# A change to a kernel

A Trainium2 kernel in raw Bass. Each change is traced through the code before it is run; then its result is given, and at the end why.

## The inputs

From the reference program:

~~~python
D_MODEL = 1024
BATCH = 1
SEQ = 256
DEPTH = 2
CHUNK = 64
N_A_LAYERS = DEPTH // 2
N_B_LAYERS = DEPTH - N_A_LAYERS
GMLP_BLOCK = 128
GMLP_WIDTH = D_MODEL
GMLP_GROUPS = 8
GMLP_GROUP_DIM = GMLP_WIDTH // GMLP_GROUPS
N_HEADS = 16
HEAD_DIM = D_MODEL // N_HEADS
LEFT_CHUNKS = 8
BAND = (LEFT_CHUNKS + 1) * CHUNK
PAD = LEFT_CHUNKS * CHUNK
REL_CLIP = 128
REL_SIZE = 2 * REL_CLIP + 1
D_FF = ((8 * D_MODEL // 3 + 127) // 128) * 128
CONV_WIDTH = 3
EPS = 1e-6
NEG_INF = -1e30
PLE_DIM = 256
SB_HEADS = 8
SB_HEAD_DIM = 64
SB_WIDTH = SB_HEADS * SB_HEAD_DIM
RW_HEADS = 8
RW_HEAD_DIM = 64
RW_WIDTH = RW_HEADS * RW_HEAD_DIM
RW_DECAY_LORA = 64
RW_AAA_LORA = 64
RW_GATE_LORA = 160
RW_GN_EPS = 64e-5
RW_IN = 3 * RW_WIDTH + RW_DECAY_LORA + RW_AAA_LORA + RW_GATE_LORA
HYB_IN = 3 * SB_WIDTH + RW_IN
HYB_OUT = SB_WIDTH + RW_WIDTH
MLA_HEADS = 16
MLA_NOPE = 64
MLA_ROPE = 32
MLA_V = 64
MLA_Q_RANK = 384
MLA_KV_RANK = 256
MLA_DOWN = MLA_Q_RANK + MLA_KV_RANK + MLA_ROPE
def setup_inputs(seed=0):
    out = dict(first_inputs(seed))
    for name, value in second_inputs(seed + 1).items():
        if name != "x":
            out[name + "_2"] = value
    return out
def setup_inputs(seed=0):
    import zlib
    import numpy as np
    out = dict(_drawn_inputs(seed))
    spreads = {}
    factors = {'a_v_norm_g': 5.007,
     'a_b_s': 7.592,
     'kv_norm_g': 8.0,
     'b_norm_g': 8.0,
     'f_conv_b': 5.26,
     'ffn_conv_b_2': 8.0,
     'ple_gate_norm_2': 5.866,
     'rw_a0_2': 4.227,
     'rw_k_k_2': 2.999,
     'rw_ln_w_2': 3.168,
     'rw_ln_b_2': 8.0,
     'mla_q_norm_2': 8.0,
     'mla_kv_norm_2': 5.198}
    for name, (base, spread) in spreads.items():
        noise = np.random.default_rng([zlib.crc32(name.encode()), seed]).standard_normal(out[name].shape)
        drawn = base * np.exp(spread * noise) if base else spread * noise
        out[name] = __import__('jax').numpy.asarray(drawn.astype(out[name].dtype))
    for name, factor in factors.items():
        out[name] = (out[name] * factor).astype(out[name].dtype)
    return out
~~~

## The kernel

This version passes the check below. Parts that the changes do not touch are left out, as marked.

~~~python
from contextlib import ExitStack
import numpy as np
import concourse.bass as bass
from concourse import mybir
F32 = mybir.dt.float32
F32R = mybir.dt.float32r
I32 = mybir.dt.int32
ALU = mybir.AluOpType
ACT = mybir.ActivationFunctionType
AX_X = mybir.AxisListType.X
P = 128
T = 256
D = 1024
KD = D // P
FF = 2816
KF = FF // P
# ... lines 17 to 22 left out
NEG = -1e30
HCON = 6 * 128 + 6 * 64
HEADS = 16
# ... lines 26 to 29 left out
MLA_SCALE = 96 ** -0.5
# ... lines 31 to 40 left out
_VECS = [("a_norm", 8), ("a_vnorm", 8), ("kv_norm", 8), ("b_norm", 8), ("f_norm0", 8), ("f_norm1", 8),
# ... lines 42 to 46 left out
         ("q_norm", 3), ("c_norm", 2), ("fin2", 8),
         ("eps", 1), ("gn_eps", 1), ("freq", 1), ("turn", 1), ("phase", 1), ("ln256", 1)]
VC, NV = {}, 0
for _name, _n in _VECS:
    VC[_name] = NV
# ... lines 52 to 58 stand in the diff
        def sem(name):
            return ctx.enter_context(nc.semaphore(name))
        def sb(name, shape, dt=F32, where=ctx):
            return where.enter_context(nc.sbuf_tensor(name, shape, dt))
        raw = [sb(f"raw{i}", [P, CHUNK]) for i in range(RING)]
        w_hi = [sb(f"w_hi{i}", [P, CHUNK], F32R) for i in range(RING)]
        w_lo = [sb(f"w_lo{i}", [P, CHUNK], F32R) for i in range(RING)]
# ... lines 66 to 73 stand in the diff
            xA = sb("xA", [P, KD, 2, T], F32R, ph)
# ... lines 75 to 86 left out
            with ExitStack() as f:
                at_qT = sb("at_qT", [P, KD, T], where=f)
# ... lines 89 to 118 stand in the diff
                w0b = sb("w0b", [P, 512], where=f)
# ... lines 120 to 138 left out
        ps = ctx.enter_context(nc.psum_tensor("ps", [P, 8, 512], F32))
        eye, ones = eye_ones[:, 0:P], eye_ones[:, P:2 * P]
        def half(bank, h):
            return ps[:, bank, T * h:T * h + T]
        def col(name, j=0, n=1):
            return vec[:, VC[name] + j:VC[name] + j + n]
# ... lines 145 to 160 left out
        sq_made = sem("sq_made")
# ... lines 162 to 167 stand in the diff
        dve_own = sem("dve_own")
# ... lines 169 to 175 left out
        down_bank = sem("down_bank")
# ... lines 177 to 183 stand in the diff
        hy_landed, lora_landed, sbk_zeroed = sem("hy_landed"), sem("lora_landed"), sem("sbk_zeroed")
# ... lines 185 to 195 left out
            sem(n) for n in ("ch_x", "ch_xs", "ch_u", "ch_us", "ch_s", "ch_st", "ch_y")]
# ... lines 197 to 207 stand in the diff
        block = ctx.enter_context(nc.Block())
# ... lines 209 to 217 left out
        class Own:
            def __init__(self, eng, s):
                self.eng, self.s, self.n = eng, s, 0
            def mark(self, ins):
                ins.then_inc(self.s, 1)
                self.n += 1
                return self.n
            def wait(self, n=None):
                self.eng.wait_ge(self.s, self.n if n is None else n)
# ... lines 227 to 245 left out
        def _(sp):
            for c in range(RING):
                sp.dma_start(raw[c][:], stream[c]).then_inc(raw_landed[c], 16)
            with sp.Fori(1, NCH // RING) as it:
                for s in range(RING):
                    sp.wait_ge(lo_made, it * RING + (s + 1 - RING))
                    src = stream[bass.ds(it * RING + s, 1)].rearrange("a p n -> p (a n)")
                    sp.dma_start(raw[s][:], src).then_inc(raw_landed[s], 16)
# ... lines 254 to 262 stand in the diff
            nc.gpsimd.memset(wsT[64:128, :, 0:64], 0.0).then_inc(gm_masked, 1)
            pool.wait_ge(h_updated, 8)
            nc.gpsimd.memset(at_k[64:128, 0:HEADS:2, :], 0.0).then_inc(k_zeroed, 1)
# ... lines 266 to 278 stand in the diff
            pool.wait_ge(h_updated, 32)
            pool.dma_start(ml_con[:], mlc).then_inc(ml_landed, 16)
            pool.dma_start(ml_pos[:], bass.AP(pos.tensor, 0, [[0, P], [1, T]])).then_inc(ml_landed, 16)
            pool.wait_ge(h_updated, 40)
            pool.dma_start(pl_in[:], p_t[1]).then_inc(p_landed, 16)
        @block.scalar
        def _(act):
            own = Own(act, act_own)
            def split_hi(c):
# ... lines 288 to 291 left out
                nc.scalar.activation(w_hi[c.slot][:], raw[c.slot][:], ACT.Copy).then_inc(hi_made, 1)
            def square_norm(n):
                for b in range(4):
# ... lines 295 to 298 left out
                    nc.scalar.activation(xt[:, 2 * b:2 * b + 2, :], hT[:, 2 * b:2 * b + 2, :],
# ... lines 300 to 312 stand in the diff
            def ffn(f):
                c0, base, both = C0[f"up{f}"], PAIRS * f, f < 2
                goff = KF if both else 0
                def linear(acc, bank, q, off):
                    for b in range(2):
                        j = 2 * q + b if isinstance(q, int) else q * 2 + b
                        last = nc.scalar.activation(acc[:, b, :], half(bank, b), ACT.Identity,
                                                    bias=dcol(f"cb{f}", j, off),
                                                    scale=dcol(f"cw{f}", j, off + 2 * (goff + KF)))
# ... lines 322 to 359 left out
            def attention(a, pr, pt, st):
                h0, m0 = HEADS * a, KD * a
# ... lines 362 to 370 stand in the diff
                    if h >= 2:
                        act.wait_ge(mixed, h0 + h - 1)
                    nc.scalar.activation(pt[h % 2][:], ps[:, 2 + h % 2, 0:384], ACT.Copy).then_inc(turned_copied, 1)
# ... lines 374 to 386 stand in the diff
            act.dma_start(wsT[:], wst).then_inc(gm_landed, 16)
            act.dma_start(bsb[:], bass.AP(bsp.tensor, 0, [[0, P], [P, KD], [1, P]])).then_inc(gm_landed, 16)
# ... lines 389 to 393 left out
            for g in range(8):
                split_hi(Chunk(g).ahead())
                act.wait_ge(chunk_used, g + 1)
                if g < 4:
                    dst = vnat[:, :, T * g:T * g + T]
                else:
                    dst = uT[:, 2 * (g - 4):2 * (g - 4) + 2, :]
                nc.scalar.activation(dst, ps[:, g % 4, :].rearrange("p (b t) -> p b t", b=2),
                                     ACT.Gelu_apprx_tanh).then_inc(gm_evac, 1)
                if g == 4:
                    act.wait_ge(gm_sums, 1)
                    nc.scalar.activation(gm_rs[:, 0:2], gm_rs[:, 2:4], ACT.Sqrt, bias=col("eps"),
                                         scale=1.0 / D).then_inc(gm_std, 1)
# ... lines 407 to 414 left out
            for g in range(12):
                split_hi(Chunk(C0["at_k"] + g).ahead())
                act.wait_ge(chunk_used, C0["at_k"] + g + 1)
                two = ps[:, g % 4, :].rearrange("p (b t) -> p b t", b=2)
                if g < 4:
                    if g == 0:
                        act.wait_ge(k_zeroed, 2)
                    nc.scalar.activation(at_k[0:64, 4 * g:4 * g + 4:2, :], two[0:64], ACT.Copy)
                    ins = nc.scalar.activation(at_k[64:128, 4 * g + 1:4 * g + 4:2, :], two[64:128], ACT.Copy)
# ... lines 424 to 430 stand in the diff
            square_norm(N_FF1)
# ... lines 432 to 455 left out
            for g in range(14):
                split_hi(Chunk(c0 + g).ahead())
                act.wait_ge(chunk_used, c0 + g + 1)
                two = ps[:, g % 3, :].rearrange("p (b t) -> p b t", b=2)
# ... lines 460 to 525 left out
            for b in range(2):
                act.wait_ge(y_var, b + 1)
                own.mark(nc.scalar.activation(slot[14][:, 2 * b:2 * b + 2, :],
                                              ps[:, b, :].rearrange("p (b t) -> p b t", b=2), ACT.Ln,
                                              bias=col("gn_eps")))
                own.wait()
                nc.scalar.activation(slot[14][:, 2 * b:2 * b + 2, :], slot[14][:, 2 * b:2 * b + 2, :], ACT.Exp,
                                     scale=-0.5).then_inc(y_rstd, 1)
# ... lines 534 to 541 left out
            def ple(i):
# ... lines 543 to 549 left out
                for b in range(4):
                    if b < 3:
                        act.wait_ge(e_done, 3 * i + b + 1)
                    else:
                        act.wait_ge(chunk_used, c0 + 1)
                    two = ps[:, b, :].rearrange("p (b t) -> p b t", b=2)
# ... lines 556 to 562 stand in the diff
# ... lines 563 to 565 left out
                    nc.scalar.activation(pl_sg[g % 2][:], ps[:, g, :].rearrange("p (b t) -> p b t", b=2),
                                         ACT.Sigmoid).then_inc(g_on, 1)
# ... lines 568 to 573 left out
            for g in range(3):
# ... lines 575 to 577 left out
                two = ps[:, g, 0:n * T].rearrange("p (b t) -> p b t", b=n)
                nc.scalar.activation(ml_c[:, 2 * g:2 * g + n, :], two, ACT.Copy)
                nc.scalar.activation(xt[:, 2 * g:2 * g + n, :], two, ACT.Square).then_inc(c_evac, 1)
# ... lines 581 to 587 stand in the diff
                nc.scalar.activation(xB[:, k, 0, :], xt[:, k, :], ACT.Copy).then_inc(c_hi, 1)
            act.wait_ge(fold_done, 1)
            src = ps[64:128, 6, 0:T].unsqueeze(1).broadcast_to([64, HEADS // 2, T])
            nc.scalar.activation(ml_k[64:128, 0:HEADS // 2, :], src, ACT.Copy).then_inc(kr_spread, 1)
            for g in range(20):
                if g in (0, 2, 5, 8, 12, 16):
                    split_hi(Chunk(C0["ml_q"] + (0, 2, 5, 8, 12, 16).index(g)).ahead())
# ... lines 595 to 601 stand in the diff
                    t, n = divmod(g - 16, 2)
                    ins = nc.scalar.activation(ml_v[:, t, 512 * n:512 * n + 512], ps[:, g % 4, :], ACT.Copy)
                ins.then_inc(ml_evac, 1)
            attention(1, ml_pr, ml_pt, ml_st)
# ... lines 606 to 612 left out
        def _(dve):
            own = Own(dve, dve_own)
            def link(ins):
                own.mark(ins)
                own.wait()
            def split_lo(c):
# ... lines 619 to 621 left out
                nc.vector.tensor_tensor(w_lo[c.slot][:], raw[c.slot][:], w_hi[c.slot][:].bitcast(F32),
                                        ALU.subtract).then_inc(lo_made, 1)
            def only_split(name, n):
                for j in range(n):
# ... lines 626 to 644 stand in the diff
                                        ALU.add).then_inc(h_updated, 1)
# ... lines 646 to 715 left out
            def attention(a, pr, st, bias):
# ... lines 717 to 750 stand in the diff
# ... lines 751 to 771 left out
            for k in range(KD):
# ... lines 773 to 775 left out
                xk = xt[:, k, :].rearrange("p (n i) -> p n i", n=2)
                link(nc.vector.scalar_tensor_tensor(
# ... lines 778 to 793 stand in the diff
            dve.wait_ge(bias_ready, 1)
            attention(0, at_pr, at_st, lambda h, t: at_bias[:, h, P:T] if t == 0 else at_bias[:, h, :])
# ... lines 796 to 798 left out
# ... lines 799 to 805 stand in the diff
            nc.vector.tensor_scalar(om_mu[:], col("rw_mu", 0, 15), -1.0, 1.0, ALU.mult, ALU.add).then_inc(mu_ready, 1)
            root(N_HY)
            dve.wait_ge(h_updated, 20)
            scale_x(OUT_HY, xA, "at_norm0")
# ... lines 810 to 835 left out
            for g in range(14):
# ... lines 837 to 843 left out
                for b in range(2 if g < 13 else 1):
                    dst = mixed_block(2 * j + b)
# ... lines 846 to 970 left out
            def ple(i):
                n, o = (N_PL0, OUT_PL0) if i == 0 else (N_PL1, OUT_PL1)
                c0 = C0[f"pl_p{i}"]
                dve.wait_ge(p_hi, i + 1)
                nc.vector.tensor_tensor(pl_x[:, :, 1, :], pl_in[:], pl_x[:, :, 0, :].bitcast(F32),
                                        ALU.subtract).then_inc(p_lo, 1)
                root(n)
# ... lines 978 to 987 stand in the diff
                    c = Chunk(c0 + 1 + g)
                    split_lo(c.ahead())
                    dve.wait_ge(g_on, 4 * i + g + 1)
                    link(nc.vector.tensor_tensor(pl_sg[g % 2][:], pl_sg[g % 2][:], pl_e[:, 2 * g:2 * g + 2, :], ALU.mult))
                    nc.vector.tensor_tensor(hT[:, 2 * g:2 * g + 2, :], hT[:, 2 * g:2 * g + 2, :], pl_sg[g % 2][:],
                                            ALU.add).then_inc(h_updated, 1)
# ... lines 994 to 1004 left out
            link(nc.vector.tensor_scalar(ml_n, ml_ang, 1.0 / two_pi, col("turn"), ALU.mult, ALU.add))
# ... lines 1006 to 1011 left out
            nc.vector.tensor_scalar(ml_ang, ml_ang, lim, -lim, ALU.min, ALU.max).then_inc(cs_arg, 1)
            for g in range(3):
                split_lo(Chunk(C0["ml_d"] + g).ahead())
            dve.wait_ge(c_evac, 3)
            dve.wait_ge(cs_made, 1)
# ... lines 1017 to 1026 stand in the diff
                    nc.vector.tensor_tensor(xB[:, k, 1, :], xt[:, k, :], xB[:, k, 0, :].bitcast(F32),
                                            ALU.subtract).then_inc(c_lo, 1)
            dve.wait_ge(fold_done, 2)
            src = ps[64:128, 7, 0:T].unsqueeze(1).broadcast_to([64, HEADS // 2, T])
            nc.vector.tensor_copy(ml_k[64:128, HEADS // 2:HEADS, :], src).then_inc(kr_spread, 1)
            for g in range(20):
                if g in (0, 2, 5, 8, 12, 16):
                    split_lo(Chunk(C0["ml_q"] + (0, 2, 5, 8, 12, 16).index(g)).ahead())
                if g < 8:
# ... lines 1036 to 1042 stand in the diff
            root(N_FF3)
            scale_x(OUT_FF3, xA, "ff_norm1")
            ffn(3)
# ... lines 1046 to 1052 stand in the diff
            def three(out, wh, wl, xh, xl, start, stop):
# ... lines 1054 to 1060 left out
            def plain(out, lhsT, rhs, start=True, stop=True):
                return nc.tensor.matmul(out, lhsT, rhs, start=start, stop=stop, skip_group_check=True)
            def weight(c, i, n=1):
                return w_hi[c.slot][:, P * i:P * (i + n)], w_lo[c.slot][:, P * i:P * (i + n)]
            def sum_squares(n):
# ... lines 1066 to 1078 stand in the diff
                last.then_inc(chunk_used, 1)
            def natural_chunk(c, bank, x, ready=None):
# ... lines 1081 to 1095 stand in the diff
                up_used = up_conv if both else prod_made
                def pair(q, par, cu, cg, ready=None, first=False):
                    if not first:
                        pe.wait_ge(up_used, q + (base - 1))
                    wide_chunk(cu, 2 * par, xA, ready)
# ... lines 1101 to 1131 left out
            def attention(a, q, k, v, pr, pt):
                h0, m0 = HEADS * a, KD * a
                def scores(h):
                    if h >= 2:
                        pe.wait_ge(max_made, h0 + h - 1)
                    plain(ps[:, h % 2, 0:P], q(h)[:, 0:P], k(h)[:, 0:P])
                    plain(ps[:, h % 2, P:384], q(h)[:, P:T], k(h)).then_inc(scored, 1)
                def turn(h):
                    pe.wait_ge(prob_made, h0 + h + 1)
# ... lines 1141 to 1147 stand in the diff
                    m, r = h // 2, 64 * (h % 2)
                    if m >= 4 and h % 2 == 0:
                        pe.wait_ge(o_lo, m0 + m - 3)
# ... lines 1151 to 1163 stand in the diff
            pe.wait_ge(vec_landed, 32)
# ... lines 1165 to 1172 left out
            for k in range(KD):
                for t in range(2):
                    last = plain(half(4 + k // 2, k % 2)[:, P * t:P * t + P], vnat[:, t, P * k:P * k + P], wsT[:, k, :])
                if k % 2:
                    last.then_inc(gm_mixed, 1)
            project("gm_o", xB, x_ready(OUT_GATED))
            ffn(0, N_FF0, OUT_FF0)
            sum_squares(N_AT)
            for g in range(12):
                if g >= 4:
                    pe.wait_ge(qkv_evac, g - 3)
                x, o = (xB, OUT_KV) if g < 8 else (xA, OUT_Q)
# ... lines 1185 to 1193 left out
            def stick_scores(u):
                if u >= 2:
                    pe.wait_ge(arg_made, u - 1)
                for i in range(2):
                    h, bank = 2 * u + i, 4 + 2 * (u % 2) + i
# ... lines 1199 to 1201 left out
            def stick_after(u):
                pe.wait_ge(log_made, u + 1)
                for i in range(2):
                    bank = 4 + 2 * (u % 2) + i
# ... lines 1206 to 1350 left out
            def ple(i):
# ... lines 1352 to 1354 left out
                pe.wait_ge(p_lo, i + 1)
                pe.wait_ge(lo_made, c.count(1))
                for b in range(KD):
                    for k in range(2):
                        last = three(half(b // 2, b % 2), *weight(c, KD * k + b), pl_x[:, k, 0, :], pl_x[:, k, 1, :],
                                     k == 0, k == 1)
# ... lines 1361 to 1373 stand in the diff
                wide_chunk(Chunk(C0["ml_d"] + g), g, xA, x_ready(OUT_ML) if g == 0 else None)
# ... lines 1375 to 1385 stand in the diff
                for i in range(HEADS * kn):
# ... lines 1387 to 1439 left out
def _constants():
    i = np.arange(P)
    s = np.arange(64)
    eye, ones = np.eye(P), np.ones((P, P))
    after = (i[:, None] > i[None, :])
# ... lines 1445 to 1450 left out
    ot = (s[:, None] < s[None, :]) & ~dt
# ... lines 1452 to 1458 stand in the diff
def kernel(**inputs):
    import concourse.bacc as bacc
    from concourse.bass_utils import run_bass_kernel_spmd
    a = {k: np.asarray(v) for k, v in inputs.items()}
# ... lines 1463 to 1532 left out
~~~

## The check

Each version is built for the chip and then run in the instruction-level simulator with its race detector on. The run must end, and the outputs must be finite and agree with the reference within bounds. A version can fail by a data race, a semaphore race, a deadlock, NaN or inf, wrong values, a read of memory that it has not written, or a refusal by the build. The simulator fills memory that was never written with NaN and refuses most reads of bytes that still belong to an earlier tile.

## Change 1, to the kernel above

~~~diff
--- before.py
+++ after.py
@@ -52,7 +52,8 @@
     NV += _n
 OUT_GM, OUT_GATED, OUT_FF0, OUT_KV, OUT_Q, OUT_FF1, OUT_HY, OUT_FF2, OUT_PL0, OUT_ML, OUT_FF3, OUT_PL1 = range(12)
 N_GM, N_FF0, N_AT, N_FF1, N_FIN1, N_HY, N_FF2, N_PL0, N_ML, N_FF3, N_PL1, N_FIN2 = range(12)
-FINAL_XT = 8 * 13
+FINAL_XT = 8 * 12
+UNITS = ((0, 1), (1, 2), (2, 4), (4, 6), (6, 8))
 EVACS = {4: 2, 8: 2, 14: 2, 16: 2}
 def build(nc, stream, x_t, vecs, wst, bsp, rel, hyc, w0, lora, mlc, pos, p_t, out):
     with ExitStack() as ctx:
@@ -66,8 +67,9 @@
         hT = sb("hT", [P, KD, T])
         vec = sb("vec", [P, NV])
         eye_ones = sb("eye_ones", [P, 2 * P])
-        rs = sb("rs", [P, T])
-        std = sb("std", [P, T])
+        std = sb("std", [P, 2])
+        rs = sb("rs", [P, 2])
+        rs_diag = sb("rs_diag", [P, 2, P])
         xB = sb("xB", [P, KD, 2, T], F32R)
         with ExitStack() as ph:
             xt = sb("xt", [P, KD, T], where=ph)
@@ -89,30 +91,32 @@
                 at_k = sb("at_k", [P, HEADS, T], where=f)
                 at_v = sb("at_v", [P, 2, D], where=f)
                 at_bias = sb("at_bias", [P, HEADS, T], where=f)
-                at_pr = [sb(f"at_pr{i}", [P, 384], where=f) for i in range(2)]
+                at_pr = [sb(f"at_pr{i}", [P, 384], where=f) for i in range(3)]
                 at_pt = [sb(f"at_pt{i}", [P, 384], where=f) for i in range(2)]
-                at_st = sb("at_st", [P, 4, 2 * HEADS], where=f)
+                at_st = sb("at_st", [P, 3, 2 * HEADS], where=f)
             with ExitStack() as f:
                 ml_q = sb("ml_q", [P, HEADS, T], where=f)
                 ml_k = sb("ml_k", [P, HEADS, T], where=f)
                 ml_v = sb("ml_v", [P, 2, D], where=f)
                 ml_c = sb("ml_c", [P, 5, T], where=f)
-                ml_rs = sb("ml_rs", [P, 2, T], where=f)
-                ml_pr = [sb(f"ml_pr{i}", [P, 384], where=f) for i in range(2)]
+                ml_rs = sb("ml_rs", [P, 2, 4], where=f)
+                ml_pr = [sb(f"ml_pr{i}", [P, 384], where=f) for i in range(3)]
                 ml_pt = [sb(f"ml_pt{i}", [P, 384], where=f) for i in range(2)]
-                ml_st = sb("ml_st", [P, 4, 2 * HEADS], where=f)
+                ml_st = sb("ml_st", [P, 3, 2 * HEADS], where=f)
                 ml_con = sb("ml_con", [P, 384], where=f)
                 ml_cs = sb("ml_cs", [P, T], where=f)
                 ml_pos = sb("ml_pos", [P, T], I32, f)
                 ml_kr = sb("ml_kr", [P, T], where=f)
             ml_bias, ml_fold = ml_con[:, 0:256], ml_con[:, 256:384]
+            ml_diag = [t[:, 0:T].rearrange("p (a t) -> p a t", a=2) for t in ml_pt]
             ml_ang, ml_n = ml_pr[0][:, 0:T], ml_pr[1][:, 0:T]
             with ExitStack() as f:
                 pl_in = sb("pl_in", [P, 2, T], where=f)
                 pl_x = sb("pl_x", [P, 2, 2, T], F32R, f)
                 pl_e = sb("pl_e", [P, KD, T], where=f)
                 pl_sq = sb("pl_sq", [P, KD, T], where=f)
-                pl_rs = sb("pl_rs", [P, T], where=f)
+                pl_rs = sb("pl_rs", [P, 4], where=f)
+                pl_diag = sb("pl_diag", [P, 2, P], where=f)
                 pl_sg = [sb(f"pl_sg{i}", [P, 2, T], where=f) for i in range(2)]
             with ExitStack() as f:
                 hcon = sb("hcon", [P, HCON], where=f)
@@ -162,6 +166,7 @@
         ss_summed = sem("ss_summed")
         std_made = sem("std_made")
         rs_made = sem("rs_made")
+        rs_spread = sem("rs_spread")
         xt_made = sem("xt_made")
         x_hi_made = sem("x_hi_made")
         x_lo_made = sem("x_lo_made")
@@ -177,7 +182,7 @@
         gm_evac, gm_sums, gm_std, gm_scaled, gm_mixed, gm_masked = [
             sem(n) for n in ("gm_evac", "gm_sums", "gm_std", "gm_scaled", "gm_mixed", "gm_masked")]
         qkv_evac, k_zeroed, bias_ready = sem("qkv_evac"), sem("k_zeroed"), sem("bias_ready")
-        bias_landed = sem("bias_landed")
+        bias_landed, bias_negated = sem("bias_landed"), sem("bias_negated")
         scored, max_made, exp_made, prob_made, prob_turned, turned_copied, mixed = [
             sem(n) for n in ("scored", "max_made", "exp_made", "prob_made", "prob_turned", "turned_copied", "mixed")]
         o_hi, o_lo = sem("o_hi"), sem("o_lo")
@@ -197,11 +202,11 @@
         y_made, y_mean, yc_made, y_sq, y_var, y_rstd, g_proj, ro_made, ro_hi, ro_lo = [
             sem(n) for n in ("y_made", "y_mean", "yc_made", "y_sq", "y_var", "y_rstd", "g_proj", "ro_made", "ro_hi",
                              "ro_lo")]
-        p_landed, p_hi, p_lo, e_done, e_evac, e_sq, e_ss, e_std, e_made, g_on = [
-            sem(n) for n in ("p_landed", "p_hi", "p_lo", "e_done", "e_evac", "e_sq", "e_ss", "e_std", "e_made", "g_on")]
-        ml_landed, cs_arg, cs_made, c_evac, kr_made, c_sq, c_ss, c_std, c_made, c_hi, c_lo = [
-            sem(n) for n in ("ml_landed", "cs_arg", "cs_made", "c_evac", "kr_made", "c_sq", "c_ss", "c_std", "c_made",
-                             "c_hi", "c_lo")]
+        p_landed, p_hi, p_lo, e_done, e_evac, e_ss, e_std, e_rs, e_spread, g_on = [
+            sem(n) for n in ("p_landed", "p_hi", "p_lo", "e_done", "e_evac", "e_ss", "e_std", "e_rs", "e_spread", "g_on")]
+        ml_landed, cs_arg, cs_made, c_evac, kr_made, c_ss, c_std, c_rs, c_spread, c_made, c_hi, c_lo = [
+            sem(n) for n in ("ml_landed", "cs_arg", "cs_made", "c_evac", "kr_made", "c_ss", "c_std", "c_rs", "c_spread",
+                             "c_made", "c_hi", "c_lo")]
         up_done, ml_evac, ml_rope, fold_done, kr_spread = [
             sem(n) for n in ("up_done", "ml_evac", "ml_rope", "fold_done", "kr_spread")]
         stored = sem("stored")
@@ -254,9 +259,10 @@
             for c in range(NCH // RING * RING, NCH):
                 sp.wait_ge(lo_made, c + 1 - RING)
                 sp.dma_start(raw[c % RING][:], stream[c]).then_inc(raw_landed[c % RING], 16)
-            sp.wait_ge(xt_made, FINAL_XT)
-            sp.dma_start(out, xt[:]).then_inc(stored, 16)
-            sp.wait_ge(stored, 16)
+            for b in range(4):
+                sp.wait_ge(xt_made, FINAL_XT + 2 * b + 2)
+                sp.dma_start(out[:, 2 * b:2 * b + 2], xt[:, 2 * b:2 * b + 2]).then_inc(stored, 16)
+            sp.wait_ge(stored, 64)
         @block.gpsimd
         def _(pool):
             pool.wait_ge(gm_landed, 32)
@@ -266,13 +272,15 @@
             nc.gpsimd.memset(at_k[0:64, 1:HEADS:2, :], 0.0).then_inc(k_zeroed, 1)
             pool.dma_start(at_bias[:], rel).then_inc(bias_landed, 16)
             pool.wait_ge(bias_landed, 16)
-            nc.gpsimd.memset(at_bias[0:64, :, 192:256], NEG).then_inc(bias_ready, 1)
+            nc.gpsimd.tensor_scalar(at_bias[:], at_bias[:], -1.0, None, ALU.mult).then_inc(bias_negated, 1)
+            pool.wait_ge(bias_negated, 1)
+            nc.gpsimd.memset(at_bias[0:64, :, 192:256], -NEG).then_inc(bias_ready, 1)
             pool.wait_ge(h_updated, 16)
             pool.dma_start(hcon[:], hyc[:, 2 * P:]).then_inc(hy_landed, 16)
             pool.dma_start(w0b[:], bass.AP(w0.tensor, 0, [[0, P], [1, 512]])).then_inc(hy_landed, 16)
             nc.gpsimd.memset(sb_k[64:128, 0:SB_HEADS:2, :], 0.0).then_inc(sbk_zeroed, 1)
             nc.gpsimd.memset(sb_k[0:64, 1:SB_HEADS:2, :], 0.0).then_inc(sbk_zeroed, 1)
-            pool.wait_ge(x_lo_made, 4 * (OUT_HY + 1))
+            pool.wait_ge(x_lo_made, 5 * (OUT_HY + 1))
             pool.dma_start(lora_w[:], lora).then_inc(lora_landed, 16)
             pool.wait_ge(h_updated, 28)
             pool.dma_start(pl_in[:], p_t[0]).then_inc(p_landed, 16)
@@ -300,13 +308,12 @@
                                          ACT.Square).then_inc(sq_made, 1)
                 nc.scalar.preload_act_table(ACT.Sqrt)
                 act.wait_ge(ss_summed, n + 1)
-                nc.scalar.activation(std[:], half(4, 0), ACT.Sqrt, bias=col("eps"),
+                nc.scalar.activation(std[:], ps[:, 4, 0:2], ACT.Sqrt, bias=col("eps"),
                                      scale=1.0 / D).then_inc(std_made, 1)
             def round_x(o, dst):
-                for b in range(4):
-                    act.wait_ge(xt_made, 8 * o + 2 * b + 2)
-                    nc.scalar.activation(dst[:, 2 * b:2 * b + 2, 0, :], xt[:, 2 * b:2 * b + 2, :],
-                                         ACT.Copy).then_inc(x_hi_made, 1)
+                for lo, hi in UNITS:
+                    act.wait_ge(xt_made, 8 * o + hi)
+                    nc.scalar.activation(dst[:, lo:hi, 0, :], xt[:, lo:hi, :], ACT.Copy).then_inc(x_hi_made, 1)
             def only_split(name, n, start=0):
                 for j in range(start, n):
                     split_hi(Chunk(C0[name] + j).ahead())
@@ -362,9 +369,9 @@
                 def exponent(h):
                     act.wait_ge(max_made, h0 + h + 1)
                     for t, (lo, hi) in enumerate(((0, P), (P, 384))):
-                        last = nc.scalar.activation(pr[h % 2][:, lo:hi], pr[h % 2][:, lo:hi], ACT.Exp,
-                                                    bias=st[:, 1, 2 * h + t:2 * h + t + 1],
-                                                    accum_out=st[:, 2, 2 * h + t:2 * h + t + 1])
+                        last = nc.scalar.activation(pr[h % 3][:, lo:hi], pr[h % 3][:, lo:hi], ACT.Exp, scale=-1.0,
+                                                    bias=st[:, 0, 2 * h + t:2 * h + t + 1],
+                                                    accum_out=st[:, 1, 2 * h + t:2 * h + t + 1])
                     last.then_inc(exp_made, 1)
                 def copy_turned(h):
                     act.wait_ge(prob_turned, h0 + h + 1)
@@ -374,13 +381,13 @@
                 def round_o(m):
                     act.wait_ge(mixed, h0 + 2 * m + 2)
                     nc.scalar.activation(xB[:, m, 0, :], half(4 + m % 4, 0), ACT.Copy).then_inc(o_hi, 1)
-                for i in range(HEADS + 3):
+                for i in range(HEADS + 4):
                     if i < HEADS:
                         exponent(i)
-                    if 1 <= i <= HEADS:
-                        copy_turned(i - 1)
-                    if i >= 4 and i % 2 == 0:
-                        round_o(i // 2 - 2)
+                    if 2 <= i <= HEADS + 1:
+                        copy_turned(i - 2)
+                    if i >= 5 and i % 2:
+                        round_o((i - 5) // 2)
             act.dma_start(hT[:], x_t).then_inc(x_landed, 16)
             act.dma_start(vec[:], vecs).then_inc(vec_landed, 16)
             act.dma_start(eye_ones[:], hyc[:, 0:2 * P]).then_inc(vec_landed, 16)
@@ -424,7 +431,7 @@
                 elif g < 8:
                     ins = nc.scalar.activation(at_v[:, :, T * (g - 4):T * (g - 3)], two, ACT.Copy)
                 else:
-                    ins = nc.scalar.activation(at_qT[:, 2 * (g - 8):2 * (g - 8) + 2, :], two, ACT.Copy, scale=0.125)
+                    ins = nc.scalar.activation(at_qT[:, 2 * (g - 8):2 * (g - 8) + 2, :], two, ACT.Copy, scale=-0.125)
                 ins.then_inc(qkv_evac, 1)
             attention(0, at_pr, at_pt, at_st)
             only_split("at_o", 4)
@@ -556,7 +563,8 @@
                     nc.scalar.activation(pl_e[:, 2 * b:2 * b + 2, :], two, ACT.Copy)
                     nc.scalar.activation(pl_sq[:, 2 * b:2 * b + 2, :], two, ACT.Square).then_inc(e_evac, 1)
                 act.wait_ge(e_ss, i + 1)
-                nc.scalar.activation(pl_rs[:], half(5, 0), ACT.Sqrt, bias=col("eps"), scale=1.0 / D).then_inc(e_std, 1)
+                nc.scalar.activation(pl_rs[:, 0:2], ps[:, 6, 0:2], ACT.Sqrt, bias=col("eps"),
+                                     scale=1.0 / D).then_inc(e_std, 1)
                 for g in range(4):
                     c = Chunk(c0 + 1 + g)
                     split_hi(c.ahead())
@@ -581,7 +589,7 @@
             nc.scalar.preload_act_table(ACT.Sqrt)
             for j, width in enumerate((384, 256)):
                 act.wait_ge(c_ss, j + 1)
-                nc.scalar.activation(ml_rs[:, j, :], half(4 + j, 0), ACT.Sqrt, bias=col("eps"),
+                nc.scalar.activation(ml_rs[:, j, 0:2], ps[:, 4 + j, 0:2], ACT.Sqrt, bias=col("eps"),
                                      scale=1.0 / width).then_inc(c_std, 1)
             for k in range(5):
                 act.wait_ge(c_made, k + 1)
@@ -595,7 +603,7 @@
                 wait_up(act, g)
                 two = ps[:, g % 4, :].rearrange("p (b t) -> p b t", b=2)
                 if g < 8:
-                    ins = nc.scalar.activation(ml_q[0:64, 2 * g:2 * g + 2, :], two[0:64], ACT.Copy, scale=MLA_SCALE)
+                    ins = nc.scalar.activation(ml_q[0:64, 2 * g:2 * g + 2, :], two[0:64], ACT.Copy, scale=-MLA_SCALE)
                 elif g < 16:
                     ins = nc.scalar.activation(ml_k[0:64, 2 * (g - 8):2 * (g - 8) + 2, :], two[0:64], ACT.Copy)
                 else:
@@ -626,19 +634,24 @@
                     split_lo(Chunk(C0[name] + j).ahead())
             def root(n):
                 dve.wait_ge(std_made, n + 1)
-                nc.vector.reciprocal(rs[:], std[:]).then_inc(rs_made, 1)
-                dve.wait_ge(rs_made, n + 1)
-            def rest_x(o, dst, b):
-                dve.wait_ge(x_hi_made, 4 * o + b + 1)
-                nc.vector.tensor_tensor(dst[:, 2 * b:2 * b + 2, 1, :], xt[:, 2 * b:2 * b + 2, :],
-                                        dst[:, 2 * b:2 * b + 2, 0, :].bitcast(F32), ALU.subtract).then_inc(x_lo_made, 1)
+                link(nc.vector.reciprocal(rs[:], std[:]))
+                for t in range(2):
+                    last = nc.vector.tensor_scalar(rs_diag[:, t, :], eye, rs[:, t:t + 1], None, ALU.mult)
+                last.then_inc(rs_made, 1)
+                dve.wait_ge(rs_spread, n + 1)
+            def rest_x(o, dst, u):
+                lo, hi = UNITS[u]
+                dve.wait_ge(x_hi_made, 5 * o + u + 1)
+                nc.vector.tensor_tensor(dst[:, lo:hi, 1, :], xt[:, lo:hi, :], dst[:, lo:hi, 0, :].bitcast(F32),
+                                        ALU.subtract).then_inc(x_lo_made, 1)
+            rest_after = {2: 0, 3: 1, 5: 2, 7: 3}
             def scale_x(o, dst, gain):
                 for k in range(KD):
-                    nc.vector.scalar_tensor_tensor(out=xt[:, k, :], in0=hT[:, k, :], scalar=col(gain, k), in1=rs[:],
+                    nc.vector.scalar_tensor_tensor(out=xt[:, k, :], in0=hT[:, k, :], scalar=col(gain, k), in1=half(5, 0),
                                                    op0=ALU.mult, op1=ALU.mult).then_inc(xt_made, 1)
-                    if k >= 3 and k % 2:
-                        rest_x(o, dst, (k - 3) // 2)
-                rest_x(o, dst, 3)
+                    if k in rest_after:
+                        rest_x(o, dst, rest_after[k])
+                rest_x(o, dst, 4)
             def add_quarter(b, bank):
                 nc.vector.tensor_tensor(hT[:, 2 * b:2 * b + 2, :], hT[:, 2 * b:2 * b + 2, :],
                                         ps[:, bank, :].rearrange("p (b t) -> p b t", b=2),
@@ -717,34 +730,31 @@
                 h0, m0 = HEADS * a, KD * a
                 def biased_max(h):
                     dve.wait_ge(scored, h0 + h + 1)
-                    if h >= 2:
-                        dve.wait_ge(prob_turned, h0 + h - 1)
+                    if h >= 3:
+                        dve.wait_ge(prob_turned, h0 + h - 2)
                     for t, (lo, hi) in enumerate(((0, P), (P, 384))):
-                        own.mark(nc.vector.tensor_tensor_reduce(
-                            pr[h % 2][:, lo:hi], ps[:, h % 2, lo:hi], bias(h, t), 1.0, -3e38, ALU.add, ALU.max,
-                            st[:, 0, 2 * h + t:2 * h + t + 1]))
-                    own.wait()
-                    nc.vector.tensor_scalar(st[:, 1, 2 * h:2 * h + 2], st[:, 0, 2 * h:2 * h + 2], -1.0, None,
-                                            ALU.mult).then_inc(max_made, 1)
+                        last = nc.vector.tensor_tensor_reduce(
+                            pr[h % 3][:, lo:hi], ps[:, h % 2, lo:hi], bias(h, t), 1.0, 3e38, ALU.add, ALU.min,
+                            st[:, 0, 2 * h + t:2 * h + t + 1])
+                    last.then_inc(max_made, 1)
                 def normalise(h):
                     dve.wait_ge(exp_made, h0 + h + 1)
-                    link(nc.vector.reciprocal(st[:, 3, 2 * h:2 * h + 2], st[:, 2, 2 * h:2 * h + 2]))
+                    link(nc.vector.reciprocal(st[:, 2, 2 * h:2 * h + 2], st[:, 1, 2 * h:2 * h + 2]))
                     for t, (lo, hi) in enumerate(((0, P), (P, 384))):
-                        last = nc.vector.tensor_scalar(pr[h % 2][:, lo:hi], pr[h % 2][:, lo:hi],
-                                                       st[:, 3, 2 * h + t:2 * h + t + 1], None, ALU.mult)
+                        last = nc.vector.tensor_scalar(pr[h % 3][:, lo:hi], pr[h % 3][:, lo:hi],
+                                                       st[:, 2, 2 * h + t:2 * h + t + 1], None, ALU.mult)
                     last.then_inc(prob_made, 1)
                 def rest_o(m):
                     dve.wait_ge(o_hi, m0 + m + 1)
                     nc.vector.tensor_tensor(xB[:, m, 1, :], half(4 + m % 4, 0), xB[:, m, 0, :].bitcast(F32),
                                             ALU.subtract).then_inc(o_lo, 1)
-                for i in range(HEADS + 3):
+                for i in range(HEADS + 5):
                     if i < HEADS:
                         biased_max(i)
                     if 1 <= i <= HEADS:
                         normalise(i - 1)
-                    if i >= 5 and i % 2:
-                        rest_o((i - 5) // 2)
-                rest_o(KD - 1)
+                    if i >= 6 and i % 2 == 0:
+                        rest_o((i - 6) // 2)
             dve.wait_ge(vec_landed, 32)
             for c in range(AHEAD):
                 split_lo(Chunk(c))
@@ -778,16 +788,16 @@
                     out=xk, in0=half(4 + k // 2, k % 2).rearrange("p (n i) -> p n i", n=2), scalar=col("a_vnorm", k),
                     in1=bsb[:, k:k + 1, :].broadcast_to([P, 2, P]), op0=ALU.mult, op1=ALU.add))
                 nc.vector.tensor_tensor(xt[:, k, :], xt[:, k, :], uT[:, k, :], ALU.mult).then_inc(xt_made, 1)
-                if k >= 3 and k % 2:
-                    rest_x(OUT_GATED, xB, (k - 3) // 2)
-            rest_x(OUT_GATED, xB, 3)
+                if k in rest_after:
+                    rest_x(OUT_GATED, xB, rest_after[k])
+            rest_x(OUT_GATED, xB, 4)
             add_projection("gm_o")
             root(N_FF0)
             scale_x(OUT_FF0, xA, "f_norm0")
             ffn(0)
             root(N_AT)
             scale_x(OUT_KV, xB, "kv_norm")
-            dve.wait_ge(x_lo_made, 4 * OUT_Q)
+            dve.wait_ge(x_lo_made, 5 * OUT_Q)
             scale_x(OUT_Q, xA, "b_norm")
             for g in range(12):
                 split_lo(Chunk(C0["at_k"] + g).ahead())
@@ -799,7 +809,7 @@
             ffn(1)
             root(N_FIN1)
             for k in range(KD):
-                ins = nc.vector.scalar_tensor_tensor(out=hT[:, k, :], in0=hT[:, k, :], scalar=col("fin1", k), in1=rs[:],
+                ins = nc.vector.scalar_tensor_tensor(out=hT[:, k, :], in0=hT[:, k, :], scalar=col("fin1", k), in1=half(5, 0),
                                                      op0=ALU.mult, op1=ALU.mult)
                 if k % 2:
                     ins.then_inc(h_updated, 1)
@@ -978,10 +988,14 @@
                 scale_x(o, xA, f"pl_gnorm{i}")
                 split_lo(Chunk(c0).ahead())
                 dve.wait_ge(e_std, i + 1)
-                link(nc.vector.reciprocal(pl_rs[:], pl_rs[:]))
+                link(nc.vector.reciprocal(pl_rs[:, 2:4], pl_rs[:, 0:2]))
+                for t in range(2):
+                    last = nc.vector.tensor_scalar(pl_diag[:, t, :], eye, pl_rs[:, 2 + t:3 + t], None, ALU.mult)
+                last.then_inc(e_rs, 1)
+                dve.wait_ge(e_spread, i + 1)
                 for k in range(KD):
                     own.mark(nc.vector.scalar_tensor_tensor(out=pl_e[:, k, :], in0=pl_e[:, k, :],
-                                                            scalar=col(f"pl_norm{i}", k), in1=pl_rs[:], op0=ALU.mult,
+                                                            scalar=col(f"pl_norm{i}", k), in1=half(7, 0), op0=ALU.mult,
                                                             op1=ALU.mult))
                 own.wait()
                 for g in range(4):
@@ -1017,10 +1031,15 @@
             nc.vector.tensor_tensor(ml_kr[64:128, :], half(2, 1)[64:128], ml_cs[64:128, :], ALU.mult).then_inc(kr_made, 1)
             for j in range(2):
                 dve.wait_ge(c_std, j + 1)
-                link(nc.vector.reciprocal(ml_rs[:, j, :], ml_rs[:, j, :]))
+                link(nc.vector.reciprocal(ml_rs[:, j, 2:4], ml_rs[:, j, 0:2]))
+                for t in range(2):
+                    last = nc.vector.tensor_scalar(ml_diag[j][:, t, :], eye, ml_rs[:, j, 2 + t:3 + t], None, ALU.mult)
+                last.then_inc(c_rs, 1)
+            for j in range(2):
+                dve.wait_ge(c_spread, j + 1)
                 for k in ((0, 1, 2), (3, 4))[j]:
                     gain = col("q_norm", k) if j == 0 else col("c_norm", k - 3)
-                    nc.vector.scalar_tensor_tensor(out=xt[:, k, :], in0=ml_c[:, k, :], scalar=gain, in1=ml_rs[:, j, :],
+                    nc.vector.scalar_tensor_tensor(out=xt[:, k, :], in0=ml_c[:, k, :], scalar=gain, in1=half(4 + j, 0),
                                                    op0=ALU.mult, op1=ALU.mult).then_inc(c_made, 1)
                 for k in ((0, 1, 2), (3, 4))[j]:
                     dve.wait_ge(c_hi, k + 1)
@@ -1036,7 +1055,7 @@
                     wait_up(dve, g)
                     nc.vector.scalar_tensor_tensor(
                         out=ml_q[64:128, 2 * g:2 * g + 2, :], in0=ps[64:128, g % 4, :].rearrange("p (b t) -> p b t", b=2),
-                        scalar=MLA_SCALE, in1=ml_cs[64:128, :].unsqueeze(1).broadcast_to([64, 2, T]), op0=ALU.mult,
+                        scalar=-MLA_SCALE, in1=ml_cs[64:128, :].unsqueeze(1).broadcast_to([64, 2, T]), op0=ALU.mult,
                         op1=ALU.mult).then_inc(ml_rope, 1)
             attention(1, ml_pr, ml_st, lambda h, t: ml_bias[:, P:T] if t == 0 else ml_bias[:, 0:T])
             add_projection("ml_o")
@@ -1046,7 +1065,7 @@
             ple(1)
             root(N_FIN2)
             for k in range(KD):
-                nc.vector.scalar_tensor_tensor(out=xt[:, k, :], in0=hT[:, k, :], scalar=col("fin2", k), in1=rs[:],
+                nc.vector.scalar_tensor_tensor(out=xt[:, k, :], in0=hT[:, k, :], scalar=col("fin2", k), in1=half(5, 0),
                                                op0=ALU.mult, op1=ALU.mult).then_inc(xt_made, 1)
         @block.tensor
         def _(pe):
@@ -1066,13 +1085,25 @@
                 for b in range(4):
                     pe.wait_ge(sq_made, 4 * n + b + 1)
                     for k in (2 * b, 2 * b + 1):
-                        last = plain(half(4, 0), ones, xt[:, k, :], start=k == 0, stop=k == KD - 1)
+                        for t in range(2):
+                            last = plain(ps[:, 4, t:t + 1], xt[:, k, P * t:P * t + P], ones[:, 0:1], k == 0 and t == 0,
+                                         k == KD - 1)
                 last.then_inc(ss_summed, 1)
+                pe.wait_ge(rs_made, n + 1)
+                plain(half(5, 0), ones, rs_diag[:].rearrange("p a t -> p (a t)")).then_inc(rs_spread, 1)
             def wide_chunk(c, bank, x, ready=None):
                 pe.wait_ge(lo_made, c.count(1))
                 for k in range(KD):
                     if ready is not None:
-                        ready(k)
+                        ready(k, x_hi_made)
+                        for part in range(2):
+                            for b in range(2):
+                                plain(half(bank, b), weight(c, 2 * k + b)[part], x[:, k, 0, :],
+                                      k == 0 and b == 0 and part == 0, False)
+                        ready(k, x_lo_made)
+                        for b in range(2):
+                            last = plain(half(bank, b), weight(c, 2 * k + b)[0], x[:, k, 1, :], False, k == KD - 1)
+                        continue
                     for b in range(2):
                         last = three(half(bank, b), *weight(c, 2 * k + b), x[:, k, 0, :], x[:, k, 1, :],
                                      k == 0 and b == 0, k == KD - 1)
@@ -1081,15 +1112,16 @@
                 pe.wait_ge(lo_made, c.count(1))
                 for k in range(KD):
                     if ready is not None:
-                        ready(k)
+                        ready(k, x_lo_made)
                     for t in range(2):
                         last = three_natural(half(bank, t), x[:, k, 0, P * t:P * t + P], x[:, k, 1, P * t:P * t + P],
                                              *weight(c, 2 * k, 2), k == 0 and t == 0, k == KD - 1)
                 last.then_inc(chunk_used, 1)
             def x_ready(o):
-                def ready(k):
-                    if k % 2 == 0:
-                        pe.wait_ge(x_lo_made, 4 * o + k // 2 + 1)
+                def ready(k, made):
+                    for u, (lo, _) in enumerate(UNITS):
+                        if lo == k:
+                            pe.wait_ge(made, 5 * o + u + 1)
                 return ready
             def ffn(f, n, o):
                 c0, base, both = C0[f"up{f}"], PAIRS * f, f < 2
@@ -1141,7 +1173,7 @@
                     if h >= 2:
                         pe.wait_ge(turned_copied, h0 + h - 1)
                     for i in range(3):
-                        last = nc.tensor.transpose(ps[:, 2 + h % 2, P * i:P * i + P], pr[h % 2][:, P * i:P * i + P], eye)
+                        last = nc.tensor.transpose(ps[:, 2 + h % 2, P * i:P * i + P], pr[h % 3][:, P * i:P * i + P], eye)
                     last.then_inc(prob_turned, 1)
                 def mix(h):
                     pe.wait_ge(turned_copied, h0 + h + 1)
@@ -1151,13 +1183,13 @@
                     out = half(4 + m % 4, 0)[r:r + 64]
                     plain(out, v[:, 0, 64 * h:64 * h + 64], pt[h % 2][:, 0:T], stop=False)
                     plain(out[:, P:T], v[:, 1, 64 * h:64 * h + 64], pt[h % 2][:, T:384], start=False).then_inc(mixed, 1)
-                for i in range(HEADS + 2):
+                for i in range(HEADS + 3):
                     if i < HEADS:
                         scores(i)
-                    if 1 <= i <= HEADS:
-                        turn(i - 1)
-                    if i >= 2:
-                        mix(i - 2)
+                    if 2 <= i <= HEADS + 1:
+                        turn(i - 2)
+                    if i >= 3:
+                        mix(i - 3)
             def project(name, x, ready):
                 for g in range(4):
                     wide_chunk(Chunk(C0[name] + g), 4 + g, x, ready if g == 0 else None)
@@ -1361,13 +1393,19 @@
                     if b % 2 and b < KD - 1:
                         last.then_inc(e_done, 1)
                 last.then_inc(chunk_used, 1)
-                for b in range(4):
-                    pe.wait_ge(e_evac, 4 * i + b + 1)
-                    for k in (2 * b, 2 * b + 1):
-                        last = plain(half(5, 0), ones, pl_sq[:, k, :], k == 0, k == KD - 1)
-                last.then_inc(e_ss, 1)
                 for g in range(4):
+                    pe.wait_ge(e_evac, 4 * i + g + 1)
                     wide_chunk(Chunk(C0[f"pl_g{i}"] + g), g, xA, x_ready(o) if g == 0 else None)
+                    if g == 0:
+                        pe.wait_ge(e_evac, 4 * i + 4)
+                        for k in range(KD):
+                            for t in range(2):
+                                last = plain(ps[:, 6, t:t + 1], pl_sq[:, k, P * t:P * t + P], ones[:, 0:1],
+                                             k == 0 and t == 0, k == KD - 1)
+                        last.then_inc(e_ss, 1)
+                    elif g == 1:
+                        pe.wait_ge(e_rs, i + 1)
+                        plain(half(7, 0), ones, pl_diag[:].rearrange("p a t -> p (a t)")).then_inc(e_spread, 1)
             ple(0)
             sum_squares(N_ML)
             for g in range(3):
@@ -1375,11 +1413,16 @@
             for j, ks in enumerate(((0, 1, 2), (3, 4))):
                 for k in ks:
                     pe.wait_ge(c_evac, k // 2 + 1)
-                    last = plain(half(4 + j, 0), ones, xt[:, k, :], k == ks[0], k == ks[-1])
+                    for t in range(2):
+                        last = plain(ps[:, 4 + j, t:t + 1], xt[:, k, P * t:P * t + P], ones[:, 0:1],
+                                     k == ks[0] and t == 0, k == ks[-1])
                 last.then_inc(c_ss, 1)
             pe.wait_ge(kr_made, 1)
             for bank in (6, 7):
                 plain(ps[:, bank, 0:T], ml_fold[64:128, :], ml_kr[64:128, :]).then_inc(fold_done, 1)
+            for j in range(2):
+                pe.wait_ge(c_rs, j + 1)
+                plain(half(4 + j, 0), ones, ml_pt[j][:, 0:T]).then_inc(c_spread, 1)
             group = 0
             pe.wait_ge(c_evac, 3)
             for kn, name, k0 in ((3, "ml_q", 0), (2, "ml_k", 3)):
@@ -1452,7 +1495,7 @@
     strict, incl = s[:, None] < s[None, :], s[:, None] <= s[None, :]
     small = [np.concatenate([m, m], 0) for m in (d, dt, ot, strict, incl, np.eye(64))]
     hyc = np.concatenate([eye, ones, after, tri, head, head / 64.0, cum, cum_x] + small, 1)
-    causal = np.where(i[None, :] <= i[:, None], 0.0, NEG)
+    causal = np.where(i[None, :] <= i[:, None], 0.0, -NEG)
     fold = (i[:, None] >= 64) & (i[:, None] % 32 == i[None, :] % 32)
     mlc = np.concatenate([np.zeros((P, P)), causal, fold], 1)
     return np.ascontiguousarray(hyc, np.float32), np.ascontiguousarray(mlc, np.float32)
~~~

### Trace

1. The hunks in order.
- `FINAL_XT` goes from 104 to 96; `UNITS` is new.
- `std`, `rs` shrink to [P,2]; `rs_diag` is new.
- `at_pr`, `ml_pr` get three buffers; `*_st` three rows; `ml_rs` [P,2,4]; `ml_diag` views `ml_pt`; `pl_rs` [P,4]; `pl_diag` is new.
- Semaphores added: `rs_spread`, `bias_negated`, `e_rs`, `e_spread`, `c_rs`, `c_spread`; removed: `e_sq`, `e_made`, `c_sq`.
- SP: four stores waiting on `xt_made`; `stored` 64.
- Pool: negates `at_bias`, memset `-NEG`; `x_lo_made` count times 5.
- ACT: Sqrt reads bank 4 columns 0:2; `round_x` in five units; Exp with `scale=-1.0`; loop skew; negated q scales; ple Sqrt from bank 6; `ml_rs` from banks 4, 5.
- DVE: `root` builds `rs_diag`; `rest_x` by units; normalisers read `half(5,0)`, `half(7,0)`, `half(4+j,0)`; min-reduce; loop skew.
- PE: column sums; spread matmuls into banks 5, 7, 4+j; `wide_chunk` splits hi and lo waits; loop skew; ple reordered.
- Constants: `causal` sign flipped.

2. `FINAL_XT`. The OUT_ list has twelve names, each worth 8 increments of `xt_made`, giving 96 before the final norm. The final loop adds 8, reaching the old 104. Store b waits for 98, 100, 102, 104 and covers k = 2b, 2b+1. `sp.wait_ge(stored, 64)` is the full count of four DMAs, so no partial value is waited on.

3. Unit counts. `round_x` waits `8*o + hi` = 1, 2, 4, 6, 8 and increments five times. `rest_x(u)` comes after k = 2, 3, 5, 7, 7 and reads `xt` up to hi = 1, 2, 4, 6, 8. Each is ordered through `x_hi_made`, which followed `xt_made`. PE waits at k = 0, 1, 2, 4, 6 for `5*o+u+1`. `5 * OUT_Q` = 20 is the end of OUT_KV (o=3). `5 * (OUT_HY + 1)` = 35 is the end of o=6. Counts agree. Other waits on `x_lo_made` would stand in left-out lines.

4. Column sums. `plain(ps[:, 4, t:t + 1], xt[...], ones[:, 0:1], k == 0 and t == 0, ...)` starts only on the first matmul. The Trainium skill, "PSUM — Partial Sum Buffer", states that the first flag clears the bank's bits and that a later group on disjoint columns overwrites at its first write. Column 1 at k=0 therefore overwrites, then accumulates. The spread `ones.T @ rs_diag` gives out[m, 128t+i] = rs[i,t], the factor of token 128t+i.

5. Norm chain. `ss_summed` → Sqrt → `std_made` → reciprocal, `link` → diag → `rs_made` → PE → `rs_spread` → DVE. No cycle. Is bank 5 free at the spread? DVE increments `rs_made` after its `add_quarter` reads, and ACT's earlier reads precede its Sqrt. Is bank 5 written while DVE reads it?
- `sum_squares(n+1)` needs `sq_made`, which follows updates of `hT` made later on DVE.
- At N_AT both `scale_x` calls read `half(5,0)` while PE writes banks `g % 4`. Bank 5 is next written in `mix` for m=1, after `prob_made`.
- ffn up pairs use `2 * par` and neighbours, banks 0 to 3 on ACT's evidence. The down part is left out.
- N_ML writes bank 5 (j=1) after `c_evac`, which follows chunks that waited for all of `x_lo_made`.
- `gm` chunks use `g % 4`.
Each operand has one PSUM input, which is legal on DVE.

6. Attention signs. Scores are negated, bias negated, masked entries +1e30. pr = -(s+b), st0 = min = -max. Exp computes exp(-pr + st0) = exp(s+b-max); masked entries give exp(-1e30) = 0. Both MLA halves of q carry `-MLA_SCALE`, and `causal` is flipped. On Pool, `bias_negated` orders the negation before the memset, and `bias_ready` releases DVE.

7. Attention schedule. PE trip i: scores(i), turn(i-2), mix(i-3). ACT: exponent(i), copy_turned(i-2), round_o. DVE: biased_max(i), normalise(i-1), rest_o.
- biased_max(3) writes `pr[0]` after `prob_turned ≥ 1`, turn(0) at PE trip 2, which needs normalise(0) at DVE trip 1. Met.
- copy_turned(2) at ACT trip 4 needs `mixed ≥ 1`, mix(0) at PE trip 3, which needs copy_turned(0) at trip 2. Met.
- mix(8), PE trip 11, needs `o_lo ≥ 1`, rest_o(0) at DVE trip 6, after round_o(0) at ACT trip 5, after mix(1) at PE trip 4. Met.
- Last: mix(15) at i=18, round_o(7) at i=19, rest_o(7) at i=20. All ranges reach these.
- scores(h) rewrites bank h%2 after `max_made ≥ h-1`, now on the last reduce of h-2.
`max_made` rides on the reduce whose accumulator output is `st[:,0]`, so Exp's bias read follows it.

8. ple. PE trip g waits `e_evac ≥ 4i+g+1` before writing bank g, which ACT evacuated. After g=0 it waits for all four and sums into bank 6. ACT evacuates four banks, then waits `e_ss`. Does PE's chunk g=0 need something behind that wait? It needs `lo_made` for chunk c0+1, split ahead by `AHEAD`, and the x units. Chunk g=1 needs c0+2 split before `e_spread`. ACT's next `split_hi` comes after the Sqrt and needs no spread. DVE's next `split_lo` sits in the g loop, after `dve.wait_ge(e_spread, i + 1)`. Before that, DVE splits `Chunk(c0).ahead()`, chunk c0+AHEAD. PE chunk c0+2 precedes `e_spread`, so AHEAD ≥ 2 is required. `AHEAD` is defined in left-out lines.

9. ple banks 6, 7. Bank 6 was last read by `add_quarter` on DVE, before `scale_x`, whose units PE awaited. Bank 7 is read after `e_spread` and rewritten only by the MLA fold, after `kr_made` from DVE. `pl_diag` is rewritten in ple(1) long after the spread, ordered through `e_std`.

10. MLA compress. ACT reads bank 4 (j=0) while PE writes bank 5. The spread into bank 4+j waits `c_rs ≥ j+1`, behind `c_std`, behind the Sqrt read. DVE reads bank 4 after `c_spread ≥ 1` while PE writes bank 5. ACT's wait for `c_made` and DVE's for `c_hi` interleave without a cycle. `ml_diag[j]` writes columns 0:256 of `ml_pt[j]` under that name before PE reads `ml_pt[j][:, 0:T]`. Its region aliases earlier phases, whose readers precede through the `hT` chain. copy_turned later rewrites `ml_pt` after `prob_turned`, which PE raises after the spread. The waits of the up-projection matmuls and their banks are left out; ACT shows `g % 4`.

11. `wide_chunk`. Hi matmuls read `x[:, k, 0, :]` after `x_hi_made`, lo after `x_lo_made`. One start flag; b=1 overwrites at its first write. Terms are hi·hi, lo·hi, hi·lo. A writer earlier by one step: bank writes now begin after `x_hi_made` unit 0, which follows `rs_spread`, hence DVE's earlier reads. For gm_o, g=0 writes bank 4 after xt k=0 is made, while DVE still must read `half(4 + k // 2, k % 2)` for k=1, which is `half(4,1)`. `project` uses bank `4 + g`, with `x_ready(OUT_GATED)`.

12. Following that. At k=0 PE waits `x_hi_made ≥ 5*1+1` = 6, raised by ACT after `xt_made ≥ 9`, DVE's k=0 only. PE then writes `half(4,0)` and `half(4,1)`. DVE's k=1 reads `half(4,1)` with nothing ordering it before that write. The old wait, `x_lo_made ≥ 4o+1`, covered k=0 and 1. Now the same bytes are read by DVE and overwritten by PE with no edge. The Trainium skill, "PSUM — Partial Sum Buffer", also counts any overlap of two engines on one bank as a collision.

13. Weighing. The missing edge in step 12 is present on every schedule and comes in the first layer, before ple. The AHEAD question is only possible and later. A data race on bank 4 at gm_o is expected first.

Verdict before the run: it fails with a data race (chance of passing: 6 in 100).

### Result

The version failed with a data race.

~~~text
PsumBankConflict: PSUM bank conflict (core 0): PE WRITE(ps) and the earlier DVE READ(ps) both use PSUM bank 4, partitions 0-31, and nothing orders them: the earlier instruction is DVE instruction #50 and engine PE is only synchronized with DVE instructions through #49.
Prior Instruction I-2235 : DVE TensorScalarPtr wait:S[gm_mixed]>=1 out=[dt.float32@xt_set+256:[[2048, 128], [1, 256]]] in=[dt.float32@ps_set+2304:[[4096, 128], [1, 256]], dt.float32@vec_set+9:[[706, 128], [1, 1]], dt.float32@bsb_set+128:[[1024, 128], [0, 2], [1, 128]]] op0=AluOpType.mult reverse0=False op1=AluOpType.add reverse1=False apply_transpose=False is_tensor_scalar_addr=False is_scalar_tensor_tensor=True is_tensor_tensor_scan=False negate_second_output=False  update:S[dve_own]++1
Current Instruction I-4937 :  PE Matmult wait:S[x_hi_made]>=6 out=[dt.float32@ps_set+2048:[[4096, 128], [1, 256]]] in=[dt.float32r@xB_set:[[4096, 128], [1, 256]], dt.float32r@w_hi0_set:[[2048, 128], [1, 128]]] start_tensor_calc=True stop_tensor_calc=False tile_size=(128, 128) tile_position=(0, 0) 
~~~

## Trying a fix

Step 12 found it: PE I-4937, after `x_hi_made` ≥ 6, overwrites bank 4 while DVE I-2235, instruction #50, still reads its second half for k=1; PE is ordered only through #49. `project("gm_o", ...)` needs DVE's second `xt_made` increment, count 10, first.

~~~diff
--- before.py
+++ after.py
@@ -1208,4 +1208,5 @@
                 if k % 2:
                     last.then_inc(gm_mixed, 1)
+            pe.wait_ge(xt_made, 8 * OUT_GATED + 2)
             project("gm_o", xB, x_ready(OUT_GATED))
             ffn(0, N_FF0, OUT_FF0)
~~~

Count 10 comes from the multiplication for k=1, which follows the `link` behind the read of `half(4, 1)`. Banks 5 to 7 are written only after chunk g=0 has awaited every unit. DVE needs nothing from `gm_o` to reach 10, so no cycle arises. The remaining risk is a later fault hidden by this stop, in ple's order, which rests on `AHEAD`, or in left-out banks and waits; the printed chains otherwise agree. Chance of passing: 82 in 100.

The patched version failed with a data race.

~~~text
RaceCondition: Serialization hazard (Pool instruction with Q7 core 0 writing SBUF partitions 64-79 then Pool instruction with Q7 core 4 writing SBUF partitions 64-79): the earlier instruction is Pool instruction #6 and engine Pool is only synchronized with Pool instructions through #5 when the current instruction issues; two Q7 cores both reading, or both writing, the same 16 SBUF partitions at the same time can corrupt data and hang the Pool engine (seen on trn2 hardware). Make the Pool engine wait for the earlier instruction's completion before it issues the current one.
Earlier instruction:
I-117 :  PL Memset wait:S[h_updated]>=8 out=[dt.float32@at_k_set+262144:[[4096, 64], [512, 8], [1, 256]]] mode=Const constant=0  update:S[k_zeroed]++1
Current instruction:
[cut]
~~~

### A second try, on top of the first

The first fault is gone; one that it hid now shows. I-117, Pool instruction #6, is the memset of `at_k[64:128, ...]`: cores are counted from its start partition, so core 0 writes partitions 64-79. The current instruction is cut off, but its core 4 writes 64-79, so it starts at partition 0 and reaches the upper half. Of the printed Pool code only the change's `tensor_scalar` on `at_bias[:]` does so. The wait on `bias_landed` covers only the DMA, not the memsets. The old `at_bias[0:64]` memset used cores 0 to 3 on the lower half alone. A wait for both `k_zeroed` increments supplies the order. The later `sb_k` memsets already follow the Pool's wait on `bias_negated`.

~~~diff
--- before.py
+++ after.py
@@ -273,4 +273,5 @@
             pool.dma_start(at_bias[:], rel).then_inc(bias_landed, 16)
             pool.wait_ge(bias_landed, 16)
+            pool.wait_ge(k_zeroed, 2)
             nc.gpsimd.tensor_scalar(at_bias[:], at_bias[:], -1.0, None, ALU.mult).then_inc(bias_negated, 1)
             pool.wait_ge(bias_negated, 1)
~~~

Each `at_k` memset adds one to `k_zeroed`, and ACT already waits for 2, so the count is reached and both memsets have completed before the negation issues. Pool waits only on its own earlier work, so no cycle arises. The memset after the negation waits on `bias_negated`. What remains is a fault later in the kernel, in ple or MLA, likely in left-out waits or bank uses if anywhere. Chance of passing: 83 in 100.

The patched version passed the check.

The runs confirm both repairs: with the first wait the bank message is gone, with the second the patched version passes, though it was not run on a chip. The patch cures both faults. It gives up only the earliest start of `gm_o`, where PE could begin k=0 after `xt_made` 9, and any overlap of the negation with the two `at_k` memsets. The first try's "the printed chains otherwise agree" was false: the Pool fault stood in printed lines.

## Why change 1 failed

The deciding rule comes from the first message: two engines on one bank and quadrant must be ordered, disjoint columns included. Before the change the read was protected by `x_lo_made ≥ 5`, which `rest_x` raised after k=3.

The second rule: consecutive Pool instructions are no barrier between the Q7 cores, as the Trainium skill, "GPSIMD Engine Reference", states. By the second message, two cores both reading, or both writing, the same 16 partitions need a wait for the earlier instruction's completion. Before the change `bias_landed` sufficed, because the memset that followed it did not reach the upper partitions.

A chip is exposed too: if the accesses to the bank overlap, the PSUM page gives status 1004 and mostly wrong read data; whether they overlap was not run.

The trace in hindsight. Steps 11 and 12 decided the first fault; the counts 6 and 9 hold. The message reports the write to `half(4, 0)`, the bank rule that step 12 put second. Step 12's "any overlap of two engines on one bank" is too wide: accesses in different quadrants of the bank do not collide. Step 6 checked the negation only against the memset after it, and so missed the second fault.

Step 9 is false in "rewritten only by the MLA fold": `mix` at m=3 and 7, `project` at g=3 and the `ple(1)` spread also write bank 7. The fold is the next writer after `ple(0)`.

Resting on left-out lines: step 5 (ffn banks), step 8 (`ahead()`, `AHEAD`), step 9 (last reader of bank 6), step 10 (up-projection waits). The patched version keeps the same `ple` lines and ran to the end, so step 8's deadlock doubt closes in the simulator.

To carry over. When a change lets the first matmul of a chunk start on an earlier or finer-grained semaphore, list every outstanding read or write by other engines in the same quadrants of its output bank, other columns included, and check that the new wait value lies behind the last of them.
